# A change to a kernel

A Trainium2 kernel in Tile. Each change is traced through the code before it is run; then its result is given, and at the end why.

## The inputs

From the reference program:

~~~python
D_MODEL = 1024
BATCH = 1
SEQ = 1024
DEPTH = 1
DEC_BATCH = 8
DEC_SEQ = 4
PAST_LEN = 2048
PAGE_SIZE = 128
HEAD_DIM = 64
N_HEADS_ATTN = 8
N_HEADS_RWKV = 8
C_ATTN = N_HEADS_ATTN * HEAD_DIM
C_RWKV = N_HEADS_RWKV * HEAD_DIM
DILATIONS = ((128, 1), (512, 4), (2048, 16))
MAX_WINDOW = 2048
N_BUCKETS = 32
MAX_DISTANCE = 2048
LORA_DECAY = 32
LORA_ICLR = 32
LORA_GATE = 64
COLS_RWKV = 3 * C_RWKV + LORA_DECAY + LORA_ICLR + LORA_GATE
D_IN = 3 * C_ATTN + COLS_RWKV
PEER_HEADS = 8
PEER_KEYS = 128
PEER_EXPERTS = PEER_KEYS * PEER_KEYS
PEER_QDIM = 256
PEER_HALF = PEER_QDIM // 2
PEER_TOPK = 16
PEER_CHUNK = 256
NORM_EPS = 1e-6
GN_EPS = 64e-5
NEG_INF = -1e30
ATTN_SCALE = HEAD_DIM ** -0.5
kernel_name = 'hymba_dilated_rwkv7_peer_step'
~~~

The reference program's inputs, by name, type and shape:

~~~text
x_prompt: float32 [1, 1024, 1024]
x_sample: float32 [8, 4, 1024]
c_prompt: float32 [1, 1024]
c_sample: float32 [8, 1024]
cache_k_win: float32 [1, 8, 2048, 8, 64]
cache_v_win: float32 [1, 8, 2048, 8, 64]
state_wkv: float32 [1, 8, 8, 64, 64]
state_shift: float32 [1, 8, 1664]
ada_w: float32 [1, 1024, 6144]
ada_b: float32 [1, 6144]
norm1_g: float32 [1, 1024]
norm2_g: float32 [1, 1024]
w_in: float32 [1, 1024, 3200]
q_norm_g: float32 [1, 64]
k_norm_g: float32 [1, 64]
rel_bias: float32 [32, 8]
mu_shift: float32 [1, 1664]
w0: float32 [1, 512]
w_w2: float32 [1, 32, 512]
a0: float32 [1, 512]
w_a2: float32 [1, 32, 512]
w_g2: float32 [1, 64, 512]
k_k: float32 [1, 512]
k_a: float32 [1, 512]
r_k: float32 [1, 8, 64]
lnx_g: float32 [1, 512]
lnx_b: float32 [1, 512]
w_out: float32 [1, 1024, 1024]
w_peer_q: float32 [1, 1024, 2048]
peer_sub_keys: float32 [1, 8, 2, 128, 128]
expert_u: float32 [1, 16384, 1024]
expert_v: float32 [1, 16384, 1024]
~~~

## The kernel

This version passes the check below. Parts that the changes do not touch are left out, as marked.

~~~python
import itertools
import math
from contextlib import ExitStack
import numpy as np
import concourse.bass as bass
import concourse.tile as tile
from concourse import mybir
from concourse._compat import with_exitstack
FT = mybir.dt.float32
FR = mybir.dt.float32r
I32 = mybir.dt.int32
U32 = mybir.dt.uint32
AF = mybir.ActivationFunctionType
OP = mybir.AluOpType
AX = mybir.AxisListType
D = 1024
T = 1024
NS = 32
N = T + NS
NT = T // 128
KD = D // 128
H = 8
C = 64
WA = 512
CR = 1664
NCR = CR // 128
DIN = 3 * WA + CR
NQ = 2048
TOPK = 16
BIG = -1.0e30
FAR = 384
NEAR = 512
NKEY = FAR + NEAR
NKS = NKEY + NS
# ... lines 35 to 40 stand in the diff
    safe = np.maximum(d, 1) / 16
    large = 16 + (np.log(safe) / math.log(2048 / 16) * 16).astype(np.int64)
    return np.where(d < 16, d, np.minimum(large, 31))
def _mult(d):
    d = np.asarray(d)
    m = ((d >= 0) & (d <= 128)).astype(np.int64)
    m += (d >= 0) & (d <= 512) & (d % 4 == 0)
    m += (d >= 0) & (d <= 2048) & (d % 16 == 0)
    return m
def _shape_constants():
    f = np.float32
    i = np.arange(128)
    out = {}
    out["ident"] = np.eye(128, dtype=f)
    out["flip"] = np.eye(128, dtype=f)[::-1]
    same64 = (i[:, None] // 64) == (i[None, :] // 64)
    strict = (same64 & (i[:, None] < i[None, :])).astype(f)
    incl = (same64 & (i[:, None] <= i[None, :])).astype(f)
    out["mask_a"] = strict
    out["mask_r"] = incl
    same32 = (i[:, None] // 32) == (i[None, :] // 32)
    out["mask_o"] = (same64 & ~same32 & (i[:, None] < i[None, :])).astype(f)
    out["mask_bd"] = same64.astype(f)
    s4 = (i[:, None] // 4) == (i[None, :] // 4)
    out["bsel"] = np.stack([((2 * p + i[:, None] // 64) == np.arange(8)[None, :]) for p in range(4)], 1).reshape(128, 32).astype(f)
# ... lines 66 to 71 stand in the diff
    b = _bucket(np.maximum(d, 0))
    tab = np.zeros((33, 1152), f)
    tab[:32] = (b[None] == np.arange(32)[:, None]) & (m[None] > 0)
    tab[32] = np.where(m > 0, np.log(np.maximum(m, 1)), BIG)
    out["btab"] = tab
    pos = np.concatenate([(16 * np.arange(FAR // 4)[:, None] + np.arange(4)[None]).ravel(),
                          np.arange(2048 - NEAR, 2048)])
    oh = np.zeros((4, 32, NKS), f)
    lm = np.full((2, 4, 4, NKS), BIG, f)
    for s in range(4):
        d = 2048 + s - pos
        m = _mult(d)
        bb = _bucket(np.maximum(d, 0))
        oh[s, :, :NKEY] = (bb[None] == np.arange(32)[:, None]) & (m[None] > 0)
        lm[:, :, s, :NKEY] = np.where(m > 0, np.log(np.maximum(m, 1)), BIG)
        for b in range(8):
            for s2 in range(4):
                d = s - s2
                if d >= 0:
                    oh[s, _bucket(d), NKEY + 4 * b + s2] = 1.0
                    lm[b // 4, b % 4, s, NKEY + 4 * b + s2] = math.log(float(_mult(d)))
    out["soh"] = oh.reshape(128, NKS)
# ... lines 94 to 96 left out
PAR = {"mu": NCR, "a0": 4, "kk": 4, "ka": 4, "rk": 4, "lg": 4, "lb": 4, "n1": KD}
# ... lines 98 to 106 left out
def tile_hybrid_step(ctx, tc, ins, outs):
    nc = tc.nc
    A = ins
    ve, sc, gp, te, sy = nc.vector, nc.scalar, nc.gpsimd, nc.tensor, nc.sync
    def open_pool(es, name, side="left"):
        return es.enter_context(tc.tile_pool(name=name, bufs=1, side=side, reuse_waits="tile"))
    def open_psum(es, name, **tags):
        pool = es.enter_context(tc.tile_pool(name=name, bufs=1, space=bass.MemoryType.PSUM, reuse_waits="tile"))
        def bank(tag, n=512):
            return pool.tile([128, n], FT, tag=tag, name=tag, bufs=tags[tag])
        return bank
    const = open_pool(ctx, "const")
    dram = ctx.enter_context(tc.tile_pool(name="dram", bufs=1, space=bass.MemoryType.DRAM))
    def load(pool, name, shape=None, src=None):
        src = A["c_" + name] if src is None else src
        t = pool.tile(list(shape or src.shape), FT, name="c_" + name)
        sy.dma_start(t, src)
        return t
    def split(src, hi, lo):
        sc.copy(hi, src)
        ve.tensor_tensor(lo, src, hi.bitcast(FT), op=OP.subtract)
    def mm3(out, l, r, first, last):
        te.matmul(out, l[0], r[0], start=first, stop=False)
        te.matmul(out, l[0], r[1], start=False, stop=False)
        te.matmul(out, l[1], r[0], start=False, stop=last)
    ident = load(const, "ident")
    flip = load(const, "flip")
    def transpose_flipped(out, x):
        te.matmul(out, x, flip, start=True, stop=True)
# ... lines 136 to 145 left out
        ve.tensor_tensor(z, y, y, op=OP.mult)
        ve.scalar_tensor_tensor(z, v, -0.5, z, op0=OP.mult, op1=OP.mult)
        ve.scalar_tensor_tensor(y, z, 1.5, y, op0=OP.add, op1=OP.mult)
        return y
    par = load(const, "par", src=A["par"])
# ... lines 151 to 153 left out
    def weave(*streams):
        live = [[g, max(n, 1), 0] for g, n in streams]
        while live:
            s = min(live, key=lambda s: (s[2] + 0.5) / s[1])
            try:
                next(s[0])
                s[2] += 1
                yield
            except StopIteration:
                live.remove(s)
    def run(g):
        for _ in g:
            pass
    mod_d = dram.tile([9, 6 * D], FT, name="mod_d")
    qkv_d = [dram.tile([NT + 1, 128, WA], FT, name=f"{x}_d") for x in "qkv"]
    pb_d = dram.tile([NCR, 128, N + 1], FT, name="pb_d")
    mix_d = dram.tile([KD, 128, N], FT, name="mix_d")
    x1_d = dram.tile([NT + 1, 128, D], FT, name="x1_d")
    h2_d = dram.tile([NT + 1, 128, D], FT, name="h2_d")
    wq_d = dram.tile([16, 128, KD, 128], FT, name="wq_d")
    bias_d = dram.tile([H, 1152], FT, name="bias_d")
    eids = [const.tile([128, 128], I32, name=f"eid{i}") for i in range(NT + 1)]
    gates = [const.tile([128, 128], FT, name=f"gate{i}") for i in range(NT + 1)]
    def col0(i):
        return NS + 128 * i if i < NT else 0
    def rows(i):
        return 128 if i < NT else NS
    def mod_rows(pool, seg, i, tag, n, bufs=1):
        t = pool.tile([128, D], FT, tag=tag, name=tag, bufs=bufs)
        o = seg * D
        if i < NT:
            sy.dma_start(t, _ap(mod_d, o, [[0, 128], [1, D]]))
        else:
            for b in range(8):
                sy.dma_start(t[4 * b:4 * b + 4, :], _ap(mod_d, (1 + b) * 6 * D + o, [[0, 4], [1, D]]))
        return t
    ab1 = const.tile([128, 2, KD, 9], FT, name="ab1")
    lastc = const.tile([128, NCR, 9], FT, name="lastc")
    qmask = const.tile([128, 2], FT, name="qmask")
    mask_bd = load(const, "mask_bd")
    scT = const.tile([128, KD, 32], FT, name="scT")
    def ada_rows(pa, pp, r, bufs):
        ps = pp("ada")
        for k in range(KD):
            for g in range(4):
                w = pa.tile([128, 512], FT, tag="adaw", name="adaw", bufs=bufs)
                c0 = (4 * r + g) * 512
                gp.dma_start(w, A["ada_w"][k * 128:(k + 1) * 128, c0:c0 + 512])
                te.matmul(ps[32 * g:32 * g + 32, :], scT[:, k], w, start=(k == 0), stop=(k == KD - 1),
# ... lines 203 to 206 left out
        for g in range(4):
            c0 = (4 * r + g) * 512
            sy.dma_start(bias[32 * g:32 * g + 32, :], _ap(A["ada_b"], c0, [[0, 32], [1, 512]]))
        md = pa.tile([128, 512], FT, tag="md", name="md", bufs=2)
        ve.tensor_tensor(md, ps, bias, op=OP.add)
        for g in range(4):
            c0 = (4 * r + g) * 512
            sy.dma_start(mod_d[:, c0:c0 + 512], md[32 * g:32 * g + 9, :])
        if r == 0:
            pt = pp("ada")
            for j in range(4):
                te.transpose(pt[:, j * 128:(j + 1) * 128], md[:, j * 128:(j + 1) * 128], ident)
            v = pt.rearrange("p (j g b) -> p g j b", j=4, g=4)
            for g in range(2):
                sc.copy(ab1[:, 1, 4 * g:4 * g + 4, :], v[:, g, :, :9])
# ... lines 222 to 225 left out
    eh = ExitStack()
    hpb = open_pool(eh, "hpb")
    hT_b = [hpb.tile([128, KD, 512], FR, name=f"hTb{s}") for s in range(2)]
    ea = ExitStack()
    hpa = open_pool(ea, "hpa")
    hT_a = [hpa.tile([128, KD, cols_a], FR, name=f"hTa{s}") for s in range(2)]
    with ExitStack() as es:
        pa = open_pool(es, "norm1")
        pp = open_psum(es, "norm1p", ada=1, tr=4)
        cT = load(pa, "cT", src=A["cT"])
        gp.memset(scT, 0.0)
        sc.activation(scT[:, :, :9], cT, AF.Silu)
        x_all = pa.tile([128, NT + 1, D], FT, name="x_all")
        ss = pa.tile([128, NT + 1], FT, name="ss")
        ve.memset(ss, 1.0)
        for i in range(NT):
            sy.dma_start(x_all[:, i], A["x"][NS + 128 * i:NS + 128 * (i + 1), :])
        sy.dma_start(x_all[:NS, NT], A["x"][:NS, :])
        run(ada_rows(pa, pp, 0, 8))
        for i in range(NT + 1):
            n = rows(i)
            junk = pa.tile([128, D], FT, tag="junk", name="junk", bufs=1)
            sc.activation(junk[:n], x_all[:n, i], AF.Square, accum_out=ss[:n, i:i + 1])
        rstd = rsqrt(pa, ss, 1.0 / D, 1e-6, [128, NT + 1], "rstd")
        for i in range(NT + 1):
            n = rows(i)
            sc.activation(x_all[:n, i], x_all[:n, i], AF.Identity, scale=rstd[:n, i:i + 1])
        pt = pp("tr")
        for k in range(KD):
            te.transpose(pt[:, k * 32:(k + 1) * 32], x_all[:NS, NT, k * 128:(k + 1) * 128], ident[:NS, :NS])
        hs = pa.tile([128, KD, 8, 4], FT, name="hs")
        ve.tensor_tensor(hs, pt[:, :256].rearrange("p (k b s) -> p k b s", k=KD, b=8),
                         ab1[:, 0, :, 1:, None].to_broadcast([128, KD, 8, 4]), op=OP.mult)
        ve.tensor_tensor(hs, hs, ab1[:, 1, :, 1:, None].to_broadcast([128, KD, 8, 4]), op=OP.add)
        split(hs.rearrange("p k b s -> p k (b s)"), hT_a[0][:, :, :NS], hT_a[1][:, :, :NS])
        for hT, t4, c0 in ((hT_a, 0, NS), (hT_b, 1, 0)):
            for k in range(KD):
                pt = pp("tr")
                for j in range(4):
                    te.transpose(pt[:, j * 128:(j + 1) * 128], x_all[:, 4 * t4 + j, k * 128:(k + 1) * 128], ident)
                hf = pa.tile([128, 512], FT, tag="hf", name="hf", bufs=2)
                sc.activation(hf, pt, AF.Identity, scale=ab1[:, 0, k, 0:1], bias=ab1[:, 1, k, 0:1])
                split(hf, hT[0][:, k, c0:c0 + 512], hT[1][:, k, c0:c0 + 512])
    def project(pw, pp, hT, tiles, blocks):
        ssq = pw.tile([128, 5, H], FT, tag="ssq", name="ssq", bufs=2)
        kg = pw.tile([128, C], FT, name="kg")
        sy.dma_start(kg, _ap(A["k_norm_g"], 0, [[0, 128], [1, C]]))
        first = tiles[0][0] == NT
        def w_group(c0, n):
            w = pw.tile([128, KD, 256], FT, tag="w", name="w", bufs=1)
            sy.dma_start(w[:, :, :n], _ap(A["w_in"], c0, [[DIN, 128], [128 * DIN, KD], [1, n]]))
            wh = pw.tile([128, KD, 256], FR, tag="wh", name="wh", bufs=2)
            wl = pw.tile([128, KD, 256], FR, tag="wl", name="wl", bufs=2)
            split(w[:, :, :n], wh[:, :, :n], wl[:, :, :n])
            return wh, wl
        for cg in (6, 2, 3, 0, 1, 4, 5):
            nch = 2 if cg < 6 else 1
            wh, wl = w_group(3 * WA + cg * 256, nch * 128)
            for cc in range(nch):
                ch = 2 * cg + cc
                pb = pw.tile([128, cols_a], FT, tag="pb", name="pb", bufs=2)
                for c0, n in blocks:
                    ps = pp("pj")
                    for k in range(KD):
                        mm3(ps[:, :n], [t[:, k, cc * 128:(cc + 1) * 128] for t in (wh, wl)],
                            [t[:, k, c0:c0 + n] for t in hT], k == 0, k == KD - 1)
                        if k == 3:
                            yield
                    sc.copy(pb[:, c0:c0 + n], ps[:, :n])
                    yield
                if first:
                    sy.dma_start(pb_d[ch, :, :NS], pb[:, :NS])
                    sy.dma_start(pb_d[ch, :, NS + 1:NS + 513], pb[:, NS:])
                    ve.tensor_copy(lastc[:, ch, 1:9], pb[:, 3:NS:4])
                else:
                    sy.dma_start(pb_d[ch, :, NS + 513:], pb[:, :512])
                    ve.tensor_copy(lastc[:, ch, 0:1], pb[:, 511:512])
        for which in (1, 0, 2):
            row = pw.tile([128, 5, WA], FT, tag="row", name="row", bufs=1)
            if which < 2:
                ve.memset(ssq, 1.0)
            for half in range(2):
                wh, wl = w_group(which * WA + half * 256, 256)
                for ti, (i, c0) in enumerate(tiles):
                    n = rows(i)
                    ps = pp("pj")
                    for k in range(KD):
                        mm3(ps[:, :256], [t[:, k, c0:c0 + 128] for t in hT], [wh[:, k], wl[:, k]],
                            k == 0, k == KD - 1)
                    sc.copy(row[:n, ti, half * 256:half * 256 + 256], ps[:n, :256])
# ... lines 316 to 323 left out
            for ti, (i, c0) in enumerate(tiles):
                n = rows(i)
                v = row[:n, ti].rearrange("p (h c) -> p h c", h=H)
# ... lines 327 to 330 left out
                if which:
                    nm = "kv"[which - 1]
                    sy.dma_start(outs[nm + "_p"][128 * i:128 * (i + 1), :] if i < NT else outs[nm + "_s"], row[:n, ti])
                sy.dma_start(qkv_d[which][i, :n, :], row[:n, ti])
            yield
        if not first:
            shr = pw.tile([128, 5, WA], FT, tag="row", name="shr", bufs=1).rearrange("p a b -> p (a b)")[:9, :CR]
            for c4 in range(4):
                n = min(4, NCR - 4 * c4)
                pt = pp("pj")
                for j in range(n):
                    te.transpose(pt[:9, j * 128:(j + 1) * 128], lastc[:, 4 * c4 + j], ident)
                sc.copy(shr[:, c4 * 512:c4 * 512 + n * 128], pt[:9, :n * 128])
# ... lines 344 to 346 left out
    def delta_consts(rc):
        for x in ("mask_a", "mask_r", "mask_o", "bsel", "halves"):
            R[x] = load(rc, x)
        R["wlora"] = load(rc, "wlora", src=A["wlora"])
# ... lines 351 to 361 left out
        for t_ in R["S"] + R["BK"] + R["Vz"] + [R["BD"]]:
            gp.memset(t_, 0.0)
# ... lines 364 to 371 left out
    def log_decay(pool, pp, lt, c0, n):
        ps = pp("rw")
        te.matmul(ps[:n, :], lt[:, c0:c0 + n], R["wlora"][:, 0], start=True, stop=True)
# ... lines 375 to 380 left out
        ps = pp("rw")
# ... lines 382 to 386 left out
    def spread(pool, pp, rn, p, n, nj):
# ... lines 388 to 407 left out
        pt = pp("rw")
# ... lines 409 to 413 left out
        ve.tensor_tensor(o, o, bv, op=OP.add)
        ve.tensor_tensor(o, o, g, op=OP.mult)
# ... lines 416 to 418 left out
    def rwkv_prompt(pp, side, qs):
        n = 256
        for qi in qs:
            t0 = 256 * qi
            with ExitStack() as es:
# ... lines 424 to 552 left out
                for j in range(2):
# ... lines 554 to 556 left out
                    for gq in range(2):
                        hd = slice(4 * gq, 4 * gq + 4)
                        pr = (2 * gq, 2 * gq + 1)
# ... lines 560 to 601 left out
                        x1 = T2("xy", 1)
# ... lines 603 to 616 left out
                        pg = pp("rw")
# ... lines 618 to 684 left out
    def attn_prompt(pp, side, tiles):
        with ExitStack() as es:
# ... lines 687 to 691 left out
            def pair(p):
                ch = slice(p * 128, (p + 1) * 128)
# ... lines 694 to 734 left out
            def values(p, j, h):
                vr = live[p][0]
                i = tiles[j]
                st = live.pop((p, j, h))
                pT = pa.tile([128, nkt, 128], FT, tag="pT", name="pT", bufs=nb)
                for g in range(0, i + 1, 4):
                    m = min(4, i + 1 - g)
                    ps = pp("at")
                    for b in range(m):
                        transpose_flipped(ps[:, b * 128:(b + 1) * 128], st[:, (g + b) * 128:(g + b + 1) * 128])
                    dst = pT[:, g:g + m].rearrange("p a b -> p (a b)")
                    if (h + g // 4) % 2:
                        ve.tensor_copy(dst, ps[:, :m * 128])
                    else:
                        sc.copy(dst, ps[:, :m * 128])
                live[p, j, "p", h] = pT
            def finish(p, j):
                vr = live[p][0]
                i = tiles[j]
                rs = live.pop((p, j))
                pTs = [live.pop((p, j, "p", h)) for h in range(2)]
                po = pp("at")
                for b in range(i + 1):
                    for h in range(2):
                        te.matmul(po[64 * h:64 * h + 64, :128], vr[:, b, h * C:(h + 1) * C], pTs[h][:, b],
                                  start=(b == 0), stop=(b == i), skip_group_check=True)
                ve.reciprocal(rs, rs)
                rr = pa.tile([128, 2, C], FT, tag="rr", name="rr", bufs=2)
                ve.tensor_copy(rr, rs[:, :, None].to_broadcast([128, 2, C]))
                transpose_flipped(po[:, 128:256], rr.rearrange("p a b -> p (a b)"))
                om = pa.tile([128, 2, 128], FT, tag="om", name="om", bufs=2)
                sc.copy(om[:, 0], po[:, :128])
                ve.tensor_tensor(om[:, 1], om[:, 0], po[:, 128:256], op=OP.mult)
                sy.dma_start(mix_d[p, :, col0(i):col0(i) + 128], om[:, 1])
# ... lines 769 to 783 left out
    def attn_sample(pp, side):
        with ExitStack() as es:
# ... lines 786 to 816 left out
            for g in range(2):
# ... lines 818 to 887 left out
                te.transpose(pt[:, :128], o2, ident)
                oT = pa.tile([128, 4, H, 4], FT, tag="soT", name="soT", bufs=2)
                sc.copy(oT.rearrange("p b h s -> p (b h s)"), pt[:, :128])
# ... lines 891 to 897 left out
    samp_d = dram.tile([8, 6, H, 4, C], FT, name="samp_d")
    ys_d = dram.tile([NS, WA], FT, name="ys_d")
    def rwkv_sample(pp, side):
        n = NS
        with ExitStack() as es:
            pm = open_pool(es, "rws", side)
            pv = pm.tile([128, NCR, 8, 4], FT, name="pv")
            raw = pm.tile([128, NCR, NS], FT, name="raws")
            shT = load(pm, "shT", src=A["shT"])
# ... lines 907 to 911 left out
            ve.tensor_tensor(xs, xs, raw, op=OP.subtract)
# ... lines 913 to 924 left out
            for p in range(4):
                psl = slice(p * 128, (p + 1) * 128)
                xk, r, v_ = xs[:, 4 + p], xs[:, p], xs[:, 8 + p]
                pn = spread(pm, pp, rn, p, n, 1)
# ... lines 929 to 937 left out
                sc.copy(g[:, p], ps[:, :n])
# ... lines 939 to 949 left out
                for j, x in enumerate((kk, kka, k2, r)):
                    te.transpose(pt[:n, j * 128:(j + 1) * 128], x, ident)
                sc.copy(tok[:, 1:5, psl], pt[:n].rearrange("p (a b) -> p a b", a=4))
                pt = pp("rw")
                te.transpose(pt[:n, :128], v_, ident)
                sc.copy(tok[:, 5, psl], pt[:n, :128])
# ... lines 956 to 960 left out
            sy.dma_start(st.rearrange("p a b -> p (a b)"), A["state"])
# ... lines 962 to 998 left out
    def project_out(pp, tiles, h2T, hcol):
        nt = len(tiles)
        c_lo = min(col0(i) for i in tiles)
        L = {}
        with ExitStack() as es:
            px = open_pool(es, "x1")
            x1s = [px.tile([128, D], FT, name=f"x1_{j}") for j in range(nt)]
            with ExitStack() as e2:
                pa = open_pool(e2, "wo")
                mh = [pa.tile([128, KD, 128 * nt], FR, name=f"mh{s}") for s in range(2)]
                for j, i in enumerate(tiles):
                    n = rows(i)
                    m = pa.tile([128, KD, 256], FT, tag="wr", name="mr", bufs=1)[:, :, :128]
                    c0 = col0(i) if i < NT else 0
                    sy.dma_start(m, mix_d[:, :, c0:c0 + 128].rearrange("k p t -> p k t"))
                    split(m, *(t[:, :, j * 128:(j + 1) * 128] for t in mh))
                    sy.dma_start(x1s[j][:n], A["x"][NS + 128 * i:NS + 128 * i + 128, :] if i < NT else A["x"][:NS, :])
                    yield
                for cq in range(4):
                    s_ = slice(256 * cq, 256 * cq + 256)
                    w = pa.tile([128, KD, 256], FT, tag="wr", name="wr", bufs=1)
                    sy.dma_start(w, _ap(A["w_out"], 256 * cq, [[D, 128], [128 * D, KD], [1, 256]]))
                    wo = [pa.tile([128, KD, 256], FR, tag=f"wo{s}", name=f"wo{s}", bufs=1) for s in range(2)]
                    split(w, *wo)
                    for j, i in enumerate(tiles):
                        n = rows(i)
                        ps = pp("mm")
                        for k in range(KD):
                            mm3(ps[:, :256], [m[:, k, j * 128:(j + 1) * 128] for m in mh], [w_[:, k] for w_ in wo],
                                k == 0, k == KD - 1)
                        g1 = pa.tile([128, 256], FT, tag="g1s" if i == NT else "g1", name="g1", bufs=1)
                        if i == NT:
                            for b in range(8):
                                sy.dma_start(g1[4 * b:4 * b + 4, :],
                                             _ap(mod_d, (1 + b) * 6 * D + 2 * D + 256 * cq, [[0, 4], [1, 256]]))
                        elif j == 0 or tiles[j - 1] == NT:
                            sy.dma_start(g1, _ap(mod_d, 2 * D + 256 * cq, [[0, 128], [1, 256]]))
                            L["g1"] = g1
                        if i < NT:
# ... lines 1038 to 1042 left out
            pa = open_pool(es, "norm2")
            n2 = pa.tile([128, D], FT, name="n2")
            sy.dma_start(n2, _ap(A["norm2_g"], 0, [[0, 128], [1, D]]))
            ss = pa.tile([128, nt], FT, name="ss2")
            ve.memset(ss, 1.0)
            for j, i in enumerate(tiles):
                n = rows(i)
                t = pa.tile([128, D], FT, tag="t", name="t2", bufs=2)
                sc.activation(t[:n], x1s[j][:n], AF.Square, accum_out=ss[:n, j:j + 1])
                sy.dma_start(x1_d[i, :n, :], x1s[j][:n])
            rs = rsqrt(pa, ss, 1.0 / D, 1e-6, [128, nt], "n2r")
            yield
            for j, i in enumerate(tiles):
                n = rows(i)
                if j == 0 or tiles[j - 1] == NT:
                    sh2, sc2 = (mod_rows(pa, sgm, i, tg, n) for sgm, tg in ((3, "sh2"), (4, "sc2")))
                    ve.scalar_tensor_tensor(sc2[:n], sc2[:n], 1.0, n2[:n], op0=OP.add, op1=OP.mult)
                t = pa.tile([128, D], FT, tag="t", name="t2", bufs=2)
# ... lines 1061 to 1063 left out
                for q in range(2):
                    pt = pp("mm")
                    for k in range(4):
                        te.transpose(pt[:, k * 128:k * 128 + n], t[:n, (4 * q + k) * 128:(4 * q + k + 1) * 128],
                                     ident[:n, :n])
                    pv = pt.rearrange("p (k t) -> p k t", k=4)[:, :, :n]
                    c0 = hcol[i]
                    sc.copy(h2T[0][:, 4 * q:4 * q + 4, c0:c0 + n], pv)
                    ve.tensor_tensor(h2T[1][:, 4 * q:4 * q + 4, c0:c0 + n], pv,
                                     h2T[0][:, 4 * q:4 * q + 4, c0:c0 + n].bitcast(FT), op=OP.subtract)
                yield
    def fold_keys(pa, pp):
        for hp_ in range(16):
            sk = pa.tile([128, 128], FT, tag="sk", name="sk", bufs=2)
            sy.dma_start(sk, A["skT"][:, hp_])
            w = pa.tile([128, D], FT, tag="wpT", name="wpT", bufs=2)
            sy.dma_start(w, A["wpT"][hp_])
            st = pa.tile([128, KD, 128], FT, tag="wst", name="wst", bufs=2)
            for q in range(2):
# ... lines 1083 to 1086 left out
                sc.copy(st[:, 4 * q:4 * q + 4], ps.rearrange("p (k t) -> p k t", k=4))
            sy.dma_start(wq_d[hp_], st)
            yield
    def route_scores(pp, h2T, tiles, hcol, vs, ius):
        with ExitStack() as es:
            pa = open_pool(es, "route")
            for g in range(8):
                w = pa.tile([128, KD, 256], FT, tag="w", name="w", bufs=1)
                for a in range(2):
                    sy.dma_start(w[:, :, a * 128:(a + 1) * 128], wq_d[2 * g + a])
                wh = pa.tile([128, KD, 256], FR, tag="wh", name="wh", bufs=2)
                wl = pa.tile([128, KD, 256], FR, tag="wl", name="wl", bufs=2)
                split(w, wh, wl)
                for j, i in enumerate(tiles):
                    n = rows(i)
                    ps = pp("mm")
                    c0 = hcol[i]
                    for k in range(KD):
                        mm3(ps[:, :256], [t[:, k, c0:c0 + 128] for t in h2T], [wh[:, k], wl[:, k]],
                            k == 0, k == KD - 1)
                    for a in range(2):
                        x = 2 * g + a
                        s = ps[:n, a * 128:(a + 1) * 128]
                        v, iu = vs[i], ius[i]
                        r = pa.tile([128, 128], FT, tag="tr", name="tr", bufs=2)
                        ve.max(v[:n, x, :8], s)
                        ve.max_index(iu[:n, x, :8], v[:n, x, :8], s)
                        ve.match_replace(r[:n], v[:n, x, :8], s, -3.0e38)
                        ve.max(v[:n, x, 8:], r[:n])
                        ve.max_index(iu[:n, x, 8:], v[:n, x, 8:], r[:n])
                    yield
    def open_picks(es, tiles):
        pa = open_pool(es, "pick")
        iota50 = load(pa, "iota50")
        vs = {i: pa.tile([128, 16, TOPK], FT, name=f"tv{i}") for i in tiles}
        ius = {i: pa.tile([128, 16, TOPK], U32, name=f"ti{i}") for i in tiles}
        return pa, iota50, vs, ius
    def route_pick(picks, i):
        pa, iota50, vs, ius = picks
        n = rows(i)
        v, eid, gate = vs[i], eids[i], gates[i]
# ... lines 1128 to 1141 left out
        top = pa.tile([128, H, TOPK], FT, tag="tt", name="tt", bufs=1)
# ... lines 1143 to 1153 left out
        ef = pa.tile([128, H, TOPK], FT, tag="te", name="te", bufs=1)
        for h in range(H):
            eq = pa.tile([128, TOPK, NCAND], FT, tag="tq", name="tq", bufs=1)
            sh = [n, TOPK, NCAND]
            ve.tensor_tensor(eq[:n], pf[:n, h, :, None].to_broadcast(sh), iota50[:n, None, :].to_broadcast(sh),
                             op=OP.is_equal)
            ve.tensor_tensor(eq[:n], eq[:n], cid[:n, h, None, :].to_broadcast(sh), op=OP.mult)
            ve.tensor_reduce(ef[:n, h], eq[:n], axis=AX.X, op=OP.add)
            if h % 4 == 3:
                yield
        ve.tensor_copy(eid[:n], ef[:n].rearrange("p h k -> p (h k)"))
        gs = pa.tile([128, H], FT, tag="th", name="th", bufs=1)
        gv = gate[:n].rearrange("p (h k) -> p h k", h=H)
        ve.tensor_tensor(gv, top[:n], top[:n, :, :1].to_broadcast([n, H, TOPK]), op=OP.subtract)
        sc.activation(gate[:n], gate[:n], AF.Exp)
        ve.tensor_reduce(gs[:n], gv, axis=AX.X, op=OP.add)
        ve.reciprocal(gs[:n], gs[:n])
        ve.tensor_tensor(gv, gv, gs[:n, :, None].to_broadcast([n, H, TOPK]), op=OP.mult)
        yield
    def gathered(gat, table, idx):
        t = gat.tile([128, D], FT, tag="row", name="row", bufs=NROW)
        gp.indirect_dma_start(out=t, out_offset=None, in_=table,
                              in_offset=bass.IndirectOffsetOnAxis(ap=idx, axis=0))
        return t
    def expert_dots(gat, pg, eid, gate, h2, npick):
# ... lines 1179 to 1184 stand in the diff
                                    accum_out=co[:, j:j + 1])
# ... lines 1186 to 1226 stand in the diff
                for x in range(8):
                    s, g = 2 * s2 + x // 4, x % 4
                    q = 32 * g + s
                    t = gathered(gat, A["expert_v"], eT[:, q:q + 1])
                    for hf in range(2):
                        te.matmul(acc[32 * g:32 * g + 32, 512 * hf:512 * hf + 512], z[:, x, 31 - s:63 - s],
                                  t[:, 512 * hf:512 * hf + 512], start=(s == 0), stop=(s == 31), skip_group_check=True)
# ... lines 1234 to 1240 stand in the diff
        for q in range(4):
            ps_ = slice(32 * q, 32 * q + 32)
# ... lines 1243 to 1266 stand in the diff
        pm = open_pool(es, "ada", "right")
        pp = open_psum(es, "proj_ap", pj=2, ada=1)
        z = pw.tile([128, NCR], FT, name="zero1")
        ve.memset(z, 0.0)
        sy.dma_start(_ap(pb_d, NS, [[N + 1, 128], [128 * (N + 1), NCR], [1, 1]]), z[:, :, None])
        ada = itertools.chain(ada_rows(pm, pp, 1, 8), ada_rows(pm, pp, 2, 8))
        run(weave((project(pw, pp, hT_a, [(NT, 0)] + [(i, col0(i)) for i in tiles_a], ((0, 272), (272, 272))), 85), (ada, 10)))
    ea.close()
    er = ExitStack()
    rc = open_pool(er, "rconst", "right")
    delta_consts(rc)
    attn_bias()
    with ExitStack() as ep:
        pr = open_psum(ep, "rwp", rw=4, py=1)
        rw = rwkv_prompt(pr, "right", (0, 1))
        with ExitStack() as es:
            pw = open_pool(es, "proj_b")
            pp = open_psum(es, "proj_bp", pj=2)
            run(weave((project(pw, pp, hT_b, [(i, 128 * (i - 4)) for i in tiles_b], ((0, 512),)), 53),
                      (itertools.islice(rw, 55), 55)))
        eh.close()
        with ExitStack() as es:
            pf = open_pool(es, "fold")
            pp = open_psum(es, "attnp", at=2, fk=1)
# ... lines 1291 to 1296 stand in the diff
    ek = ExitStack()
    picks = open_picks(ek, tiles_a)
    with ExitStack() as es:
        pp = open_psum(es, "outap", mm=3)
        h2p = open_pool(es, "h2a")
        h2T = [h2p.tile([128, KD, 512], FR, name=f"h2Ta{s}") for s in range(2)]
        hcol = {i: 128 * i for i in tiles_a}
        run(project_out(pp, tiles_a, h2T, hcol))
# ... lines 1305 to 1314 stand in the diff
        at = attn_prompt(pp, "right", tiles_b)
# ... lines 1316 to 1338 stand in the diff
    a = {}
    a["x"] = np.concatenate([g["x_sample"].reshape(NS, D), g["x_prompt"][0]], 0)
    c = np.concatenate([g["c_prompt"], g["c_sample"]], 0)
    a["cT"] = np.ascontiguousarray(c.T.reshape(KD, 128, 9).transpose(1, 0, 2))
    a["ada_w"] = g["ada_w"][0]
    a["ada_b"] = g["ada_b"]
    a["w_in"] = g["w_in"][0]
    a["k_norm_g"] = g["k_norm_g"]
    cols = lambda v: v.reshape(-1, 128).T
    par = {"mu": g["mu_shift"][0], "a0": g["a0"][0], "kk": g["k_k"][0], "ka": g["k_a"][0],
           "rk": g["r_k"][0].reshape(-1), "lg": g["lnx_g"][0], "lb": g["lnx_b"][0], "n1": g["norm1_g"][0]}
    a["par"] = np.concatenate([cols(par[k]) for k in PAR], 1)
    a["q_norm_g"] = g["q_norm_g"]
    a["norm2_g"] = g["norm2_g"]
    a["w_out"] = g["w_out"][0]
# ... lines 1354 to 1359 stand in the diff
    wl[32, 0] = g["w0"][0]
    wl[32:64, 1] = g["w_a2"][0]
    wl[64:, 2] = g["w_g2"][0]
    a["wlora"] = wl
    a["shT"] = g["state_shift"][0].reshape(8, NCR, 128).transpose(2, 1, 0)
    a["state"] = g["state_wkv"][0].reshape(8, H, 2, 2048).transpose(2, 0, 1, 3).reshape(128, 2048)
    a["rel_bias"] = g["rel_bias"]
    pos = np.concatenate([(16 * np.arange(FAR // 4)[:, None] + np.arange(4)[None]).ravel(),
                          np.arange(2048 - NEAR, 2048)])
    a["kc"] = g["cache_k_win"][0][:, pos].reshape(8, NKEY, 4, 128).transpose(0, 3, 2, 1)
    a["vc"] = g["cache_v_win"][0][:, pos].reshape(8, NKEY, WA)
    for k, v in CONSTS.items():
        a["c_" + k] = v
    return {k: np.ascontiguousarray(v) for k, v in a.items()}
_OUTS = {
    "k_p": (T, WA), "v_p": (T, WA), "k_s": (NS, WA), "v_s": (NS, WA), "sh_p": (1, CR), "sh_s": (8, CR),
    "wkv_p": (H, C, C), "wkv_s": (128, 2048),
    "y_p": (T, D), "y_s": (NS, D),
}
def kernel(**inputs):
    from concourse import bacc
    from concourse.bass_utils import run_bass_kernel_spmd
    arrays = _layout(inputs)
    nc = bacc.Bacc("TRN2", target_bir_lowering=False, num_devices=1)
    ia = {n: nc.dram_tensor("in_" + n, a.shape, mybir.dt.from_np(a.dtype), kind="ExternalInput").ap()
# ... lines 1385 to 1389 left out
    o = {n: np.asarray(r.results[0]["out_" + n]) for n in _OUTS}
    ws = o["wkv_s"].reshape(2, 8, H, 32, C).transpose(1, 2, 0, 3, 4).reshape(1, 8, H, C, C)
    return (o["y_p"].reshape(1, T, D), o["y_s"].reshape(8, 4, D),
            o["k_p"].reshape(1, 1, T, H, C), o["v_p"].reshape(1, 1, T, H, C),
            o["wkv_p"].reshape(1, 1, H, C, C), o["sh_p"].reshape(1, 1, CR),
            o["k_s"].reshape(1, 8, 4, H, C), o["v_s"].reshape(1, 8, 4, H, C),
            np.ascontiguousarray(ws), o["sh_s"].reshape(1, 8, CR))
~~~

## The check

Each version is built for the chip and then run in the instruction-level simulator with its race detector on. The run must end, and the outputs must be finite and agree with the reference within bounds. A version can fail by a data race, a semaphore race, a deadlock, NaN or inf, wrong values, a read of memory that it has not written, or a refusal by the build. The simulator fills memory that was never written with NaN and refuses most reads of bytes that still belong to an earlier tile. Tile gives a tile its slot at its first write; tiles of one tag take their slots in the order in which the code first writes them, while other ready work may be reordered; a deadlock over slots is found when the kernel is built. The race detector takes semaphore waits and drains, with what follows from them, as order. Queue order serves between TensorE's matmuls and transposes, except in the row-tile case below; on another engine it does not order a compute instruction's write after an earlier compute instruction's read, whatever the distance. It also counts as data races, when nothing orders them, two engines on one PSUM bank and 32-partition quadrant, reads included; two matmuls from different row tiles of one tiling mode into one bank and quadrant; and two Pool instructions in which different Q7 cores both read or both write the same 16 partitions, the cores being counted from each operand's start partition. A wait on an engine's compute instruction covers its earlier compute instructions. Most reads of SBUF or PSUM bytes last written under another tensor's name are refused, padding included.

## Change 1, to the kernel above

~~~diff
--- before.py
+++ after.py
@@ -35,6 +35,7 @@
 RECTS = ((0, 1, 16), (1, 1, 8), (2, 1, 5), (3, 1, 4), (4, 1, 3), (5, 3, 2), (8, 8, 1))
 NROW = 6
 VPE = (1, 1, 1, 1, 1, 1, 1, 1)
+POOL_LO = ()
 NCAND = sum(a * b for _, a, b in RECTS)
 def _bucket(d):
     d = np.asarray(d, dtype=np.int64)
@@ -66,6 +67,7 @@
     out["hm"] = np.repeat((((i[:, None] // 4) % 8) == np.arange(8)[None, :])[:, :, None], 1, 2).reshape(128, 8).astype(f)
     out["halves"] = np.stack([i < 64, i >= 64], 1).astype(f)
     out["iota50"] = np.repeat(np.arange(NCAND, dtype=f)[None], 128, 0)
+    out["iota128"] = np.repeat(np.arange(128, dtype=f)[None], 128, 0)
     out["qsel"] = np.tile(np.eye(32, dtype=f), (4, 1))
     d = 1023 - np.arange(1152)
     m = _mult(d)
@@ -1179,6 +1181,7 @@
         hp2 = pg("gh", D)
         sc.copy(hp2, h2)
         co = gat.tile([128, 128], FT, tag="co", name="co", bufs=2)
+        dots[eid.tensor.name] = co
         for j in range(npick):
             t = gathered(gat, A["expert_u"], eid[:, j:j + 1])
             ve.tensor_tensor_reduce(out=t, in0=t, in1=hp2, scale=1.0, scalar=0.0, op0=OP.mult, op1=OP.add,
@@ -1186,41 +1189,46 @@
             yield
         sc.activation(co[:, :npick], co[:, :npick], AF.Gelu)
         ve.tensor_tensor(co[:, :npick], co[:, :npick], gate[:, :npick], op=OP.mult)
-        yield co
-    def finish(pool, acc, i, n, src=None):
-        x1 = pool.tile([128, D], FT, tag="row", name="fx", bufs=NROW)
+    dots = {}
+    def finish(pool, acc, i, n, tags=("row", "row"), bufs=NROW):
+        x1 = pool.tile([128, D], FT, tag=tags[0], name="fx", bufs=bufs)
         sy.dma_start(x1[:n], x1_d[i, :n, :])
-        g2 = mod_rows(pool, 5, i, "row", n, NROW)
+        g2 = mod_rows(pool, 5, i, tags[1], n, bufs)
         ve.tensor_tensor(g2[:n], acc[:n], g2[:n], op=OP.mult)
         ve.tensor_tensor(x1[:n], x1[:n], g2[:n], op=OP.add)
         if i < NT:
             sy.dma_start(outs["y_p"][128 * i:128 * (i + 1), :], x1)
         else:
             sy.dma_start(outs["y_s"], x1[:n])
-    def gather_tile(gat, pg, i, eid, gate, Z):
+    def gather_u(gat, pg, i):
         h2 = gat.tile([128, D], FT, tag="h2", name="h2", bufs=1)
         sy.dma_start(h2, h2_d[i])
-        for co in expert_dots(gat, pg, eid, gate, h2, 128):
+        yield from expert_dots(gat, pg, eids[i], gates[i], h2, 128)
+    def sum_rows(gat, acc, co, eid, npick):
+        for j in range(npick):
+            t = gathered(gat, A["expert_v"], eid[:, j:j + 1])
+            if j == 0:
+                ve.tensor_scalar(acc, t, co[:, 0:1], None, op0=OP.mult)
+            else:
+                ve.scalar_tensor_tensor(acc, t, co[:, j:j + 1], acc, op0=OP.mult, op1=OP.add)
             yield
-        acc = pg("gh", D)
+    def gather_v(gat, acc_bank, i, Z):
+        eid = eids[i]
+        co = dots[eid.tensor.name]
         if Z is None:
-            for j in range(128):
-                t = gathered(gat, A["expert_v"], eid[:, j:j + 1])
-                if j == 0:
-                    ve.tensor_scalar(acc, t, co[:, 0:1], None, op0=OP.mult)
-                else:
-                    ve.scalar_tensor_tensor(acc, t, co[:, j:j + 1], acc, op0=OP.mult, op1=OP.add)
-                yield
+            acc = acc_bank()
+            yield from sum_rows(gat, acc, co, eid, 128)
         else:
             ef = gat.tile([128, 128], FT, tag="ef", name="ef", bufs=1)
             ve.tensor_copy(ef, eid)
-            pt = pg("gh", D)
+            pt = acc_bank()
             te.transpose(pt[:, :128], ef, ident)
             te.transpose(pt[:, 128:256], co, ident)
             eT = gat.tile([128, 128], I32, tag="eT", name="eT", bufs=1)
             ve.tensor_copy(eT, pt[:, :128])
             cT = gat.tile([128, 32, 4], FT, tag="cT", name="cT", bufs=1)
             ve.tensor_copy(cT, pt[:, 128:256].rearrange("p (g s) -> p s g", g=4))
+            acc = acc_bank()
             for s2 in range(16):
                 z = Z[s2 % 2]
                 ve.tensor_copy(z[:, :, 31], cT[:, 2 * s2:2 * s2 + 2].rearrange("p s g -> p (s g)"))
@@ -1234,7 +1242,8 @@
                     yield
         finish(gat, acc, i, 128)
         yield
-    def gather_sample(gat, pg, eid, gate):
+    def gather_sample(gat, pg, acc_bank):
+        eid, gate = eids[NT], gates[NT]
         h2 = gat.tile([128, D], FT, tag="h2", name="h2", bufs=1)
         e4 = gat.tile([128, 32], I32, tag="e4", name="e4", bufs=1)
         g4 = gat.tile([128, 32], FT, tag="g4", name="g4", bufs=1)
@@ -1243,24 +1252,108 @@
             sy.dma_start(h2[ps_], h2_d[NT, :NS, :])
             sy.dma_start(e4[ps_], eid[:NS, ps_])
             sy.dma_start(g4[ps_], gate[:NS, ps_])
-        for co in expert_dots(gat, pg, e4, g4, h2, 32):
-            yield
-        acc = pg("gh", D)
-        for j in range(32):
-            t = gathered(gat, A["expert_v"], e4[:, j:j + 1])
-            if j == 0:
-                ve.tensor_scalar(acc, t, co[:, 0:1], None, op0=OP.mult)
-            else:
-                ve.scalar_tensor_tensor(acc, t, co[:, j:j + 1], acc, op0=OP.mult, op1=OP.add)
-            yield
+        yield from expert_dots(gat, pg, e4, g4, h2, 32)
+        acc = acc_bank()
+        yield from sum_rows(gat, acc, dots[e4.tensor.name], e4, 32)
         part = gat.tile([128, D], FT, tag="row", name="part", bufs=NROW)
         sc.copy(part, acc)
         qsel = load(gat, "qsel")
-        tot = pg("gh", D)
+        tot = acc_bank()
         for hf in range(2):
             te.matmul(tot[:NS, 512 * hf:512 * hf + 512], qsel, part[:, 512 * hf:512 * hf + 512], start=True, stop=True)
         finish(gat, tot, NT, NS)
         yield
+    NDENSE = 512
+    g_d = dram.tile([128, 128, NDENSE], FT, name="g_d")
+    def spread_gates(pa, pp, i, c0):
+        eid, gate = eids[i], gates[i]
+        keys = pa.tile([128, 2, 128], I32, tag="keys", name="keys", bufs=1)
+        ve.tensor_scalar(keys[:, 0], eid, 7, None, op0=OP.arith_shift_right)
+        ve.tensor_scalar(keys[:, 1], eid, 127, None, op0=OP.bitwise_and)
+        kf = pa.tile([128, 2, 128], FT, tag="kf", name="kf", bufs=1)
+        ve.tensor_copy(kf, keys)
+        pt = pp("gb")
+        for x, src in enumerate((kf[:, 0], kf[:, 1], gate)):
+            te.transpose(pt[:, x * 128:(x + 1) * 128], src, ident)
+        tr = pa.tile([128, 3, 128], FT, tag="tr3", name="tr3", bufs=2)
+        sc.copy(tr, pt[:, :384].rearrange("p (x t) -> p x t", x=3))
+        stage = pa.tile([128, 128, 128], FT, tag="stage", name="stage", bufs=1)
+        for t4 in range(32):
+            ps = pp("gb")
+            for j in range(4):
+                t = 4 * t4 + j
+                a = pa.tile([128, 128], FT, tag="oha", name="oha", bufs=4)
+                b = pa.tile([128, 128], FT, tag="ohb", name="ohb", bufs=4)
+                ve.tensor_scalar(a, iota128, tr[:, 0, t:t + 1], tr[:, 2, t:t + 1], op0=OP.is_equal, op1=OP.mult)
+                ve.tensor_scalar(b, iota128, tr[:, 1, t:t + 1], None, op0=OP.is_equal)
+                te.matmul(ps[:, j * 128:(j + 1) * 128], b, a, start=True, stop=True)
+            sc.copy(stage[:, :, 4 * t4:4 * t4 + 4], ps.rearrange("p (t i) -> p i t", t=4))
+            yield
+        sy.dma_start(g_d[:, :, c0:c0 + 128].rearrange("i p t -> p i t"), stage)
+        yield
+    def split2(src, hi, lo, j):
+        sc.copy(hi, src)
+        (gp if j in POOL_LO else ve).tensor_tensor(lo, src, hi.bitcast(FT), op=OP.subtract)
+    def dense(pa, pp, h2T, c0, tiles):
+        nt = len(tiles)
+        n = 128 * nt
+        NG = 4
+        acc = pa.tile([128, nt, 2, 512], FT, name="dacc")
+        C_, V_ = {}, {}
+        def hidden(b):
+            u = pa.tile([128, KD, 128], FT, tag="u", name="u", bufs=2)
+            sy.dma_start(u, A["uT"][b])
+            uh = pa.tile([128, KD, 128], FR, tag="uh", name="uh", bufs=2)
+            ul = pa.tile([128, KD, 128], FR, tag="ul", name="ul", bufs=2)
+            split2(u, uh, ul, 4 * (b % 2))
+            g = pa.tile([128, n], FT, tag="g", name="g", bufs=2)
+            sy.dma_start(g, g_d[b])
+            ps = pp("ds", n)
+            for k in range(KD):
+                mm3(ps, (uh[:, k], ul[:, k]), [t[:, k, c0:c0 + n] for t in h2T], k == 0, k == KD - 1)
+            t = pa.tile([128, n], FT, tag="act", name="act", bufs=2)
+            sc.activation(t, ps, AF.Gelu)
+            ve.tensor_tensor(t, t, g, op=OP.mult)
+            ch = pa.tile([128, n], FR, tag="ch", name="ch", bufs=2 * NG)
+            cl = pa.tile([128, n], FR, tag="cl", name="cl", bufs=2 * NG)
+            split(t, ch, cl)
+            C_[b] = (ch, cl)
+        def values(grp, dh):
+            for b in range(NG * grp, NG * grp + NG):
+                v = pa.tile([128, 512], FT, tag="v", name="v", bufs=2)
+                sy.dma_start(v, A["expert_v"][128 * b:128 * b + 128, 512 * dh:512 * dh + 512])
+                vh = pa.tile([128, 512], FR, tag="vh", name="vh", bufs=6)
+                vl = pa.tile([128, 512], FR, tag="vl", name="vl", bufs=6)
+                split2(v, vh, vl, b % 4)
+                V_[b, dh] = (vh, vl)
+        def output(grp, dh, tt):
+            ps = pp("do")
+            for x in range(NG):
+                b = NG * grp + x
+                mm3(ps, [c[:, 128 * tt:128 * tt + 128] for c in C_[b]], V_[b, dh], x == 0, x == NG - 1)
+            if grp == 0:
+                ve.tensor_copy(acc[:, tt, dh], ps)
+            else:
+                ve.tensor_tensor(acc[:, tt, dh], acc[:, tt, dh], ps, op=OP.add)
+        ngrp = 128 // NG
+        for grp in range(-1, ngrp):
+            todo = []
+            if grp >= 0:
+                values(grp, 0)
+                todo = [(dh, tt) for dh in range(2) for tt in range(nt)]
+            per = (len(todo) + NG - 1) // NG
+            for x in range(NG):
+                if grp + 1 < ngrp:
+                    hidden(NG * (grp + 1) + x)
+                    yield
+                for dh, tt in todo[x * per:(x + 1) * per]:
+                    if (dh, tt) == (1, 0):
+                        values(grp, 1)
+                    output(grp, dh, tt)
+                    yield
+        for j, i in enumerate(tiles):
+            finish(pa, acc[:, j].rearrange("p a b -> p (a b)"), i, 128, ("fx", "fg"), 1)
+            yield
     tiles_a, tiles_b = [0, 1, 2, 3], [4, 5, 6, 7]
     with ExitStack() as es:
         pw = open_pool(es, "proj_a")
@@ -1291,6 +1384,7 @@
             run(weave((rw, 65), (itertools.chain(weave((attn_prompt(pp, "left", tiles_a), 90), (fold_keys(pf, pp), 16)),
                                                  attn_sample(pp, "left")), 130)))
     gat = open_pool(ctx, "gat")
+    iota128 = load(gat, "iota128")
     Z = [gat.tile([128, 8, 63], FT, name=f"Z{j}") for j in range(2)]
     for z in Z:
         gp.memset(z, 0.0)
@@ -1305,10 +1399,12 @@
         run(route_scores(pp, h2T, tiles_a, hcol, picks[2], picks[3]))
     run(route_pick(picks, 0))
     pg = open_psum(ctx, "gatp", gh=1)
-    def gather(tiles):
-        for i in tiles:
-            yield from gather_tile(gat, pg, i, eids[i], gates[i], Z if VPE[i] else None)
-    ga = gather(tiles_a)
+    bank_g = lambda: pg("gh", D)
+    def gather_early():
+        for i in tiles_a[:2]:
+            yield from gather_u(gat, pg, i)
+            yield from gather_v(gat, bank_g, i, Z if VPE[i] else None)
+    ga = gather_early()
     with ExitStack() as ep:
         pr = open_psum(ep, "rwp2", rw=3, py=1)
         pp = open_psum(ep, "attnp2", at=2)
@@ -1316,23 +1412,34 @@
         run(weave((itertools.islice(ga, 130), 130), (itertools.chain(*(route_pick(picks, i) for i in tiles_a[1:])), 12),
                   (itertools.islice(at, 30), 30)))
         ek.close()
-        run(weave((itertools.islice(ga, 300), 300), (rwkv_prompt(pr, "left", (2, 3)), 120),
+        run(weave((itertools.islice(ga, 200), 200), (rwkv_prompt(pr, "left", (2, 3)), 120),
                   (itertools.chain(at, rwkv_sample(pr, "right")), 90)))
     er.close()
+    h2p = open_pool(ctx, "h2b")
+    h2T = [h2p.tile([128, KD, 544], FR, name=f"h2Tb{s}") for s in range(2)]
+    hcol = {i: NS + 128 * (i - 4) for i in tiles_b}
+    hcol[NT] = 0
     with ExitStack() as es:
-        pp = open_psum(es, "outbp", mm=3)
+        pp = open_psum(es, "outbp", mm=3, gb=2)
         tb = [NT] + tiles_b
         picks = open_picks(es, tb)
-        h2p = open_pool(es, "h2b")
-        h2T = [h2p.tile([128, KD, 544], FR, name=f"h2Tb{s}") for s in range(2)]
-        hcol = {i: NS + 128 * (i - 4) for i in tiles_b}
-        hcol[NT] = 0
-        run(weave((itertools.islice(ga, 300), 300),
-                  (itertools.chain(project_out(pp, tb, h2T, hcol), route_scores(pp, h2T, tb, hcol, picks[2], picks[3]),
-                                   *(route_pick(picks, i) for i in tiles_b + [NT])), 31 + 40 + 20)))
-    run(ga)
-    run(gather(tiles_b))
-    run(gather_sample(gat, pg, eids[NT], gates[NT]))
+        def route_b():
+            yield from project_out(pp, tb, h2T, hcol)
+            yield from route_scores(pp, h2T, tb, hcol, picks[2], picks[3])
+            with ExitStack() as e2:
+                pa = open_pool(e2, "spread")
+                for i in tiles_b:
+                    yield from weave((route_pick(picks, i), 4), (spread_gates(pa, pp, i - 1, 128 * (i - 5)), 33)) if i > 4 else route_pick(picks, i)
+                yield from weave((route_pick(picks, NT), 4), (spread_gates(pa, pp, 7, 384), 33))
+        run(weave((ga, 200), (route_b(), 31 + 40 + 20 + 130)))
+    pd = open_psum(ctx, "densep", ga=1, ds=2, do=2)
+    bank_a = lambda: pd("ga", D)
+    def gather_late():
+        yield from gather_u(gat, pg, 2)
+        yield from weave((gather_v(gat, bank_a, 2, Z if VPE[2] else None), 129), (gather_u(gat, pg, 3), 129))
+        yield from weave((gather_v(gat, bank_a, 3, Z if VPE[3] else None), 129), (gather_sample(gat, pg, bank_g), 129))
+    pa = open_pool(ctx, "dense")
+    run(weave((gather_late(), 128 * 4 + 64), (dense(pa, pd, h2T, NS, tiles_b), 390)))
 def _layout(i):
     f = np.float32
     g = {k: np.asarray(v) for k, v in i.items()}
@@ -1354,6 +1461,7 @@
     a["wpT"] = g["w_peer_q"][0].reshape(D, 16, 128).transpose(1, 2, 0)
     a["skT"] = g["peer_sub_keys"][0].reshape(16, 128, 128).transpose(2, 0, 1)
     a["expert_u"] = g["expert_u"][0]
+    a["uT"] = g["expert_u"][0].reshape(128, 128, KD, 128).transpose(0, 3, 2, 1)
     a["expert_v"] = g["expert_v"][0]
     wl = np.zeros((128, 3, WA), f)
     wl[:32, 0] = g["w_w2"][0]
~~~

### Trace

1. Hunks in order.
- `POOL_LO = ()`; constant `iota128` [128,128].
- `expert_dots` stores `co` in `dots` and no longer yields it.
- `finish` takes tags and bufs.
- `gather_tile` splits into `gather_u` and `gather_v(acc_bank)`, with `sum_rows` shared.
- `gather_sample` uses `acc_bank`.
- New: DRAM `g_d` [128,128,512], `spread_gates` (PSUM `gb`, a 64 KiB `stage`), `split2`, and `dense` (PSUM `ds`, `do`).
- Main part: early gathers for tiles 0 and 1, `h2b` moved to `ctx`, `gb=2`, pool `densep` (`ga=1, ds=2, do=2`), late weave.
- Input `uT`.

2. PSUM banks. `gh` and `ga` are 1024 fp32, so two banks each. Second rwkv phase: gh 2 + rw 3 + py 1 + at 2 = 8. Route phase: 2 + mm 3 + gb 2 = 7. Dense phase: 2 + ga 2 + ds 2 + do 2 = 8. Eight banks exist, so every phase fits.

3. SBUF in the last phase, per partition.
- `dense`: `dacc` 16384; `u` 8192; `uh`+`ul` 16384; `g` 4096; `act` 4096; `ch`+`cl` 8·2048·2 = 32768; `v` 4096; `vh`+`vl` 24576; `fx`+`fg` 8192. Sum 118784.
- `h2b`: 2·8·544·4 = 34816.
- `gat`: rows 24576, h2 4096, co 1024, ef/eT/cT 1536, Z 4032, iota 512, small ones about 400. About 36.2 kB.
- Printed `const`: about 13 kB.

The total is about 198 KiB against the Trainium skill's usable figure of about 208 KiB (SBUF page). The margin is near 10 KiB.

4. SBUF while spreading: `stage` 65536 plus keys, kf, tr3, oha and ohb at about 9 KiB, over const, gat, h2b (82 KiB) and picks. The `route` and `x1` pools are closed by then. This is far below the limit. `h2b` was already resident during `project_out`, so that peak grows only by `iota128`.

5. Pool nesting. `h2b` opens in `ctx` after `ek.close()` and `er.close()`. `outbp`, `picks` and `spread` then nest above it and close before `densep` and `dense`. `ga` opens no pool while it is woven, so the order stays last in, first out.

6. Is `co` still alive when `gather_v` reads it? Tag `co` has 2 slots. Order: u0, v0, u1, v1, u2, then v2 with u3, then v3 with sample. The fourth `co` (u3) takes u1's slot, and v1 has finished. The fifth (sample) takes u2's slot after v2 has ended. Keys are `eid0`..`eid3` and `e4`, by distinct tensor names, and `dots[...]` is set in the first step of `expert_dots`, before each lookup. Whether a tile exposes `.tensor.name` rests on it behaving as an AP, which the direct `.bitcast` and `.rearrange` uses show; an AP carries its tensor handle.

7. Does the single `gh` buffer deadlock? Early: `hp2`, then `pt`, then `acc`, each after the last reader of the one before: `ve.tensor_copy(cT, pt[:, 128:256]...)` precedes the new `acc = acc_bank()`. Late: v2 uses `ga` while u3 uses `gh`; v3 uses `ga` after `finish` read v2's accumulator. Sample takes `hp2`, `acc`, `tot` in turn on `gh`, and `sc.copy(part, acc)` comes before `tot`. No use of an old tile follows the next write, so no cycle forms.

8. Tag `row` (6 slots) with two woven gather streams: each gathered tile is consumed before its stream yields. `finish` takes two rows and ends within one step. In traced order at most a few are held.

9. `spread_gates` legality and meaning. `eid` is int32 and the outputs of `arith_shift_right` 7 and `bitwise_and` 127 are int32; bit operations pass raw bits on VectorE. The copy to fp32 is exact. Three transposes fill 384 columns, and exactly 384 are copied into `tr`. For token t, `a[j,i] = (i==key0)·gate` and `b[j,e] = (e==key1)`. `matmul(ps, b, a)` gives `[e,i]`, summed over the 128 picks, so an expert chosen by several heads gets the sum of its gates. Could four `start=True` matmuls in one bank spoil each other? The bits are cleared, not the data (PSUM page), and none accumulates later. That closes it.

10. `stage` receives `p i t` from `p (t i)`: t4 = 0 writes t 0..3, t4 = 16 writes 64..67, t4 = 31 writes 124..127. All 128 columns are written before the DMA. The DMA writes `g_d[i,p,t]` with the partition in dim 0 of `stage`; 16384 runs over 16 engines is 1024 each, under 65,535. The calls: tile 4 → 0, 5 → 128, 6 → 256, 7 → 384. `yield from weave(...) if i > 4 else route_pick(...)` parses as a conditional, and each tile's pick is traced before its spread. Thus all 512 columns exist before `g_d[b]` is read, under a tile name that Tile tracks.

11. `hidden(b)`. `uT` is [block, p, k, e], dim = 128k+p, matching `h2T`'s transposes of column block k. Columns 32:544 are tiles 4..7 at 32, 160, 288, 416, all written in `project_out`. Output [128 experts, 512 tokens] is one bank. Gelu first, then times `g`: the same order as `expert_dots`. Partition e of `g_d[b]` is expert 128b+e, which is the id encoding used by the gathers.

12. `ch`/`cl`, 8 slots. grp = -1 writes b 0..3; grp 0 writes 4..7 and reads 0..3; grp 1's first write (b = 8) takes slot 0, whose readers ended in grp 0. At grp 15, b = 64 takes 56's slot, read in grp 14. At grp 31 nothing is written and 124..127 are read. The slots suffice.

13. `vh`/`vl`, 6 slots. `values(grp,0)` takes four. `per` = 2, so (0,0)..(0,3) are traced in x = 0,1; at x = 2 `(1,0)` calls `values(grp,1)`, needing two of the four old slots, whose readers are all earlier. The next group's four come after (1,3). A hazard would need an output of dh 0 after (1,0); the `todo` order excludes it.

14. `output`: four blocks of three matmuls, start at x = 0 and stop at x = 3. `ds` and `do` hold separate banks, so no other group's start clears theirs. `dacc` is set by `tensor_copy` at grp 0 for every (tt, dh), then added to. `finish` reads `acc[:, j]` flattened to 1024, in dh order 0:512, 512:1024. Split operands keep three of the four products, as `project` does.

15. PE neighbours: `gather_v` accumulates at partitions 32g in `ga` with K = 128, and every new matmul has K = 128, so no different row tiles meet in a bank. `POOL_LO` is empty, so `split2` stays on VectorE and the only Pool work added is gathers. `dense`'s loads from `sy` carry no cast.

16. `finish` for NT uses `tot[:NS]`, and `e4`, `g4` and `h2` are filled over all four quadrants. Transposing all of `co` happens only for 128-pick tiles, all columns written.

17. Weighing: no fault was followed to an end. The riskiest new access is the read of `g_d[b]` in `hidden`, closed by the four `spread_gates` calls that cover columns 0..511 before `dense` is traced. What remains is the roughly 10 KiB SBUF margin, and the integer immediates' acceptance. The forecast is that the version passes.

Verdict before the run: it passes the check (chance of passing: 80 in 100).

### Result

The version passed the check.

## Why change 1 passed

A near version deadlocked:

~~~text
DeadlockException: Deadlock detected!
Tile ga_31808 (needed by I-31813, InstTensorScalarPtr from kernel.py::1211) is waiting for a slot of tag 'ga' (without tag= or offset=, a tile's tag is its name) of pool 'densep' (bufs=1); all of that tag's slots are held by ga_30226.
Tile row_32043 (needed by I-32046, InstDMACopy from kernel.py::1177) is waiting for a slot of tag 'row' (without tag= or offset=, a tile's tag is its name) of pool 'gat' (bufs=6); all of that tag's slots are held by row_31809, row_31834, row_31899, row_31924, row_31949, row_32038.
If the tiles on a line above must be live at the same time, raise bufs= for their tag or give some of them another tag.
[cut]
~~~

From that version to this one:

~~~diff
--- before.py
+++ after.py
@@ -1438,5 +1438,5 @@
         yield from gather_u(gat, pg, 2)
         yield from weave((gather_v(gat, bank_a, 2, Z if VPE[2] else None), 129), (gather_u(gat, pg, 3), 129))
-        yield from weave((gather_v(gat, bank_a, 3, Z if VPE[3] else None), 129), (gather_sample(gat, pg, bank_a), 129))
+        yield from weave((gather_v(gat, bank_a, 3, Z if VPE[3] else None), 129), (gather_sample(gat, pg, bank_g), 129))
     pa = open_pool(ctx, "dense")
     run(weave((gather_late(), 128 * 4 + 64), (dense(pa, pd, h2T, NS, tiles_b), 390)))
~~~

The easiest place to break is the last weave in `gather_late()`. `gather_v(gat, bank_a, 3, ...)` takes the only `ga` slot for its accumulator and keeps it until its 128 picks are summed and `finish` has read it. Meanwhile `gather_sample(gat, pg, bank_g)` needs an accumulator of its own after its 32 dots. `bank_g` supplies it from `gh`, where `u3`'s `hp2` and the sample's own `hp2` have had their last readers by then. `tot` follows on `gh` only after `sc.copy(part, acc)`.

The near version passed `bank_a`. Its message shows `ga_31808` waiting on `ga_30226`. Line 1211 is the `ve.tensor_scalar(acc, t, co[:, 0:1], ...)` of `sum_rows`, which only the sample runs while every entry of `VPE` is 1, so this is the sample's accumulator waiting on tile 3's. The sample's first expert-v row cannot be consumed until that slot comes free. Rows of both streams share tag `row` in first-write order, and all six slots are held. Tile 3's remaining gathers need row slots, so its accumulator never finishes: a cycle.

The deciding rule comes from the stated slot rule and the message: a tile waiting for a single-slot tag must not hold up the shared slots that the current holder still needs. Separate tags `ga` and `gh` break the cycle.

On a chip. No chip run of this version is shown, and a pass in the simulator leaves that open.

The trace in hindsight. The forecast was right. Step 7 decided it: tile 3 on `ga`, the sample on `gh`, each `gh` tile after the last reader of the one before. Step 8 closed the shared `row` tag more loosely.

Step 15 is false in "the only Pool work added is gathers". Row gathers fall from 8·256 + 64 = 2112 to 4·256 + 64 = 1088, so none are added.

Step 6 took `eid.tensor.name` on inference from tiles acting as access patterns. The pass settles this for this build, together with the integer immediates doubted in step 17.

To carry over. When two generators are woven and share one tag of row buffers, check that each long-lived accumulator has a slot of its own, from a different single-slot tag or by a raised `bufs=`. Otherwise the waiting stream can hold the rows that the holder needs to finish.
